# A change to a kernel

A Trainium2 kernel in Tile for eight cores. Each change is traced through the code before it is run; then its result is given, and at the end why.

## The inputs

From the reference program:

~~~python
D_MODEL = 2048
BATCH = 1
SEQ = 512
DEPTH = 2
HEAD_DIM = 128
N_MIX_HEADS = 8
GDN_QK_HEADS = 4
MIX_WIDTH = N_MIX_HEADS * HEAD_DIM
GDN_QK_WIDTH = GDN_QK_HEADS * HEAD_DIM
N_MEM = 256
MEM_HEADS = 4
MEM_WIDTH = MEM_HEADS * HEAD_DIM
CONV_WIDTH = 4
GDN_CHUNK = 64
SB_BLOCK = 128
SB_SUB = 32
PEER_HEADS = 4
PEER_NKEYS = 128
PEER_EXPERTS = PEER_NKEYS * PEER_NKEYS
PEER_QDIM = 256
PEER_HALF = PEER_QDIM // 2
PEER_HALF_TOPK = 16
PEER_TOPK = 8
PEER_BLOCK = 128
N_MIXERS = 2
N_GDN_LAYERS = (DEPTH + 1) // 2
N_SB_LAYERS = DEPTH // 2
DN_ALPHA = (2.0 * DEPTH) ** 0.25
DN_BETA = (8.0 * DEPTH) ** -0.25
LN_EPS = 1e-5
RMS_EPS = 1e-6
GDN_CONV_CH = 2 * GDN_QK_WIDTH + MIX_WIDTH
GDN_IN = 2 * GDN_QK_WIDTH + 2 * MIX_WIDTH + 2 * N_MIX_HEADS + MEM_WIDTH
SB_IN = 3 * MIX_WIDTH + MEM_WIDTH
kernel_name = 'hybrid_gdn_stickbreak_peer_deepnorm'
~~~

The reference program's inputs, by name, type and shape, before any split over the cores:

~~~text
x: bfloat16 [1, 512, 2048]
mem: bfloat16 [1, 256, 2048]
gdn_w_in: bfloat16 [1, 2048, 3600]
gdn_conv: bfloat16 [1, 4, 2048]
gdn_a_log: bfloat16 [1, 8]
gdn_dt_bias: bfloat16 [1, 8]
gdn_onorm: bfloat16 [1, 128]
sb_w_in: bfloat16 [1, 2048, 3584]
mem_w_kv: bfloat16 [2, 2048, 1024]
w_out: bfloat16 [2, 1536, 2048]
ln_mix_g: bfloat16 [2, 2048]
ln_mix_b: bfloat16 [2, 2048]
peer_w_q: bfloat16 [2, 2048, 1024]
peer_keys: bfloat16 [2, 2, 128, 128]
peer_u: bfloat16 [2, 16384, 2048]
peer_v: bfloat16 [2, 16384, 2048]
ln_ffn_g: bfloat16 [2, 2048]
ln_ffn_b: bfloat16 [2, 2048]
~~~

## The kernel

This version passes the check below. Parts that the changes do not touch are left out, as marked.

~~~python
import math
from concourse import mybir
import concourse.bass as bass
from concourse.kernels.custom_comms.mesh import tile_mesh_allgather_device, tile_mesh_alltoall_device
AX = ("core_a", "core_b", "hbm")
ALU = mybir.AluOpType
AF = mybir.ActivationFunctionType
F32 = mybir.dt.float32
BF = mybir.dt.bfloat16
U32 = mybir.dt.uint32
I32 = mybir.dt.int32
P = 128
RG = [list(range(8))]
ALPHA = 4.0 ** 0.25
NEG = -1.0e30
SCALE = 128.0 ** -0.5
# ... lines 17 to 22 stand in the diff
class K:
    pass
def kernel(tc, ins, outs):
    nc = tc.nc
    with (
        tc.tile_pool(name="const", bufs=1) as cp,
        tc.tile_pool(name="work", bufs=1) as wp,
        tc.tile_pool(name="psum", bufs=8, space=bass.MemoryType.PSUM) as pp,
    ):
        emit(tc, nc, ins, outs, cp, wp, pp)
def emit(tc, nc, ins, outs, cp, wp, pp):
    X = mybir.AxisListType.X
    nc.scalar.preload_act_table_set("natural_log_exp_and_others")
    def bank(dtype=F32, shape=None):
        n = 512 if dtype == F32 else 1024
        return pp.tile(shape or [P, n], dtype, name="bank")
    def slotA(shape, dtype=BF):
# ... lines 40 to 45 stand in the diff
    nc.gpsimd.memset(ident[:], 0.0)
    nc.gpsimd.affine_select(out=ident[:], in_=ident[:], pattern=[[-1, P]], compare_op=ALU.not_equal, fill=1.0, base=0, channel_multiplier=1)
    x_in = ins["x"]
    win = ins["gdn_w_in"]
    w0 = win[0]
    conv = ins["gdn_conv"]
    xt = [slotA([P, 2048]) for _ in range(4)]
    for t in range(4):
        nc.sync.dma_start(out=xt[t][:], in_=x_in[0, t * P:(t + 1) * P, :])
    spid = nc.sync.partition_id()
    sqh = spid // 2
    cw = gp.tile([13, P], BF, name="cw")
    nc.sync.dma_start(out=cw[0:4, :], in_=conv[0, :, bass.ds(sqh * 128, 128)])
    nc.sync.dma_start(out=cw[4:8, :], in_=conv[0, :, bass.ds(sqh * 128 + 512, 128)])
    nc.sync.dma_start(out=cw[8:12, :], in_=conv[0, :, bass.ds(spid * 128 + 1024, 128)])
    wba = gp.tile([P, 16, 32], BF, name="wba")
    nc.vector.memset(wba[:], 0.0)
    nc.scalar.dma_start(out=wba[:, :, 0:16], in_=w0[:, 3072:3088].rearrange("(k p) c -> p k c", p=P))
    nc.scalar.dma_start(out=cw[12:13, :], in_=ins["gdn_onorm"][0:1, :])
    alog = gp.tile([P, 2], BF, name="alog")
    nc.scalar.dma_start(out=alog[:, 0:1], in_=ins["gdn_a_log"][0].partition_broadcast(P))
    nc.scalar.dma_start(out=alog[:, 1:2], in_=ins["gdn_dt_bias"][0].partition_broadcast(P))
    def load_cols(b, src2d, off, ncols):
        nc.sync.dma_start(out=b[:], in_=src2d[:, bass.ds(off, ncols)].rearrange("(k p) c -> p k c", p=P))
        return b
# ... lines 71 to 85 stand in the diff
        for q in range(4):
            nc.sync.dma_start(out=b[q * 32:(q + 1) * 32, :], in_=x_in[0, bass.ds(spid * 64 + H * 32, 32), q * 512:(q + 1) * 512])
        xown.append(b)
    lnp = cp.tile([32, 512], BF, name="lnp")
    for i, nm in enumerate(["ln_mix_g", "ln_mix_b", "ln_ffn_g", "ln_ffn_b"]):
        nc.sync.dma_start(out=lnp[i * 8:(i + 1) * 8, :], in_=ins[nm][:, :].rearrange("l (h f) -> (l h) f", h=4))
    keys = gp.tile([P, 2, 2, P], BF, name="keys")
    nc.sync.dma_start(out=keys[:], in_=ins["peer_keys"][:, :, :, :].rearrange("l p n c -> n l p c"))
    def load_wqm(src, off, mk):
        r = []
        for i in range(4):
            b = mk(i)
            nc.sync.dma_start(out=b[:], in_=src[i * 512:(i + 1) * 512, off:off + 512].rearrange("(k p) c -> p k c", p=P))
            r.append(b)
        return r
    def load_wout(l, rng):
        r = []
        for i in rng:
            b = slotA([P, 2048])
            nc.sync.dma_start(out=b[:], in_=ins["w_out"][l, i * P:(i + 1) * P, :])
            r.append(b)
        return r
    def load_wpq(l, rng):
        r = []
        for i in rng:
            b = slotB([P, 2, 1024])
# ... lines 112 to 128 stand in the diff
    onesf = gconst("onesf", [P, P], F32, gp)
    nc.gpsimd.memset(onesf[:], 1.0)
    onesb = gconst("onesb", [P, P], BF, gp)
    nc.gpsimd.memset(onesb[:], 1.0)
    mstr = gconst("mstr", [P, P], BF)
    nc.gpsimd.memset(mstr[:], 0.0)
    nc.gpsimd.affine_select(out=mstr[:], in_=mstr[:], pattern=[[1, P]], compare_op=ALU.is_gt, fill=NEG, base=0, channel_multiplier=-1)
    minc = gconst("minc", [P, P], BF, gp)
    nc.gpsimd.memset(minc[:], 0.0)
    nc.gpsimd.affine_select(out=minc[:], in_=minc[:], pattern=[[1, P]], compare_op=ALU.is_ge, fill=NEG, base=0, channel_multiplier=-1)
# ... lines 139 to 163 stand in the diff
    ntri = gconst("ntri", [P, P], BF)
    nc.gpsimd.memset(ntri[:], -1.0)
    nc.gpsimd.affine_select(out=ntri[:], in_=ntri[:], pattern=[[-1, P]], compare_op=ALU.is_ge, fill=0.0, base=0, channel_multiplier=1)
    nones = gconst("nones", [P, P], BF)
    nc.gpsimd.memset(nones[:], -1.0)
    mul01 = gconst("mul01", [P, P], F32)
    nc.gpsimd.memset(mul01[:], 1.0)
    nc.gpsimd.affine_select(out=mul01[:], in_=mul01[:], pattern=[[1, P]], compare_op=ALU.is_gt, fill=0.0, base=0, channel_multiplier=-1)
    iota8 = gconst("iota8", [P, 8], F32)
    nc.gpsimd.iota(iota8[:], pattern=[[1, 8]], base=0, channel_multiplier=0, allow_small_or_imprecise_dtypes=True)
    epsl = gconst("epsl", [P, 4], F32)
    nc.vector.memset(epsl[:, 1:2], 1.0e-6)
    nc.vector.memset(epsl[:, 2:3], -0.5)
    nc.vector.memset(epsl[:, 3:4], 1.0)
    ppid = nc.tensor.partition_id()
    def evac(i, out, in_):
        if i % 2:
            nc.scalar.copy(out=out, in_=in_)
        else:
            nc.vector.tensor_copy(out, in_)
    man = tc.manual_schedule(engines={mybir.EngineType.PE})
    man.__enter__()
    xT = gp.tile([P, 16, 512], BF, name="xT")
    for t in range(4):
        for g in range(2):
# ... lines 189 to 203 stand in the diff
            kb = c * 4 + i
# ... lines 205 to 238 stand in the diff
    nc.scalar.activation(negA[:], alf[:, 0:1], AF.Exp)
    yy = gp.tile([P, 8], F32, name="yy")
    nc.vector.tensor_scalar(out=yy[:, 0:4], in0=bac[:, :, 1], scalar1=alf[:, 1:2], scalar2=None, op0=ALU.add)
    nc.vector.tensor_scalar(out=yy[:, 4:8], in0=bac[:, :, 0], scalar1=-1.0, scalar2=None, op0=ALU.mult)
    ga = gp.tile([P, 8], F32, name="ga")
    nc.scalar.activation(ga[:], yy[:], AF.Abs)
    nc.scalar.activation(ga[:], ga[:], AF.Exp, scale=-1.0)
    nc.scalar.activation(ga[:], ga[:], AF.Ln, bias=epsl[:, 3:4])
    spc = gp.tile([P, 8], F32, name="spc")
# ... lines 248 to 319 stand in the diff
            y = bank(F32, [P, 2, P])
            for i in range(2):
                nc.tensor.matmul(y[:, i, :], lhsT=Ul(l)[:, hf * 2 + i, :], rhs=(ident[:] if l == 0 else Pm[hf][:, i, :]), start=True, stop=True)
            z = gp.tile([P, 2, P], BF, name="invz", bufs=4)
            nc.vector.scalar_tensor_tensor(out=z[:], in0=y[:], scalar=-1.0, in1=id4[:], op0=ALU.mult, op1=ALU.add)
            zz.append(z)
        return zz
    def inv_pq(l, zz):
        for hf in range(2):
            z = zz[hf]
            if l == 0:
                Pm[hf] = z
                q0 = gp.tile([P, 2, P], BF, name="invq", bufs=4)
                nc.vector.tensor_tensor(out=q0[:], in0=id4[:], in1=Ul(0)[:, hf * 2:hf * 2 + 2, :], op=ALU.subtract)
# ... lines 334 to 342 left out
            qn = bank(F32, [P, 2, P])
            for i in range(2):
                nc.tensor.matmul(qn[:, i, :], lhsT=z[:, i, :], rhs=Qm[hf][:, i, :], start=True, stop=True)
            q1 = gp.tile([P, 2, P], BF, name="invq", bufs=4)
            evac(hf, q1[:], qn[:])
            Qm[hf] = q1
    fills = []
    def fill(k=1):
# ... lines 351 to 378 stand in the diff
        tk = bank(BF, [P, 4, P])
        for n in range(4):
            nc.tensor.transpose(tk[:, n, :], kh_[:, n, :], ident[:])
        nc.vector.tensor_tensor(out=VK[:, :, 128:256], in0=tk[:], in1=bc(1), op=ALU.mult)
        nc.vector.tensor_tensor(out=KA[:, :, 0:128], in0=tk[:], in1=bc(2), op=ALU.mult)
# ... lines 384 to 390 stand in the diff
    def f_kv(l, c):
        if c == 0:
# ... lines 393 to 415 stand in the diff
        for i in range(2):
            nc.tensor.matmul(ps[:, i, :], lhsT=Qm[hf][:, i, :], rhs=VK[:, hf * 2 + i, :], start=True, stop=True)
        for i in range(2):
            evac(i, uw[:, hf * 2 + i, :], ps[:, i, :])
    GT = gp.tile([P, 4, P], BF, name="pb2")
    AT = gp.tile([P, 4, P], BF, name="silu2")
    ops = bank(F32, [P, 4, P])
    S = [None] * 4
    bps = bank(F32, [P, 3, P])
    xps = {}
    def mk_x(n):
        ps = bank(F32, [P, 256])
        nc.tensor.matmul(ps[:], lhsT=uw[:, n, 128:256], rhs=KA[:, n, :], start=True, stop=True)
        if n < 3:
            nc.vector.scalar_tensor_tensor(out=AT[:, n, :], in0=ident[:], scalar=eexp[:, 3, n:n + 1], in1=ps[:, 0:128], op0=ALU.mult, op1=ALU.subtract)
        nc.vector.tensor_tensor(out=GT[:, n, :], in0=eqqg[:, 1, n, :], in1=ps[:, 128:256], op=ALU.subtract)
    def mk_s(n):
        nc.tensor.matmul(bps[:, n, :], lhsT=KA[:, n, 0:128], rhs=uw[:, n, 0:128], start=True, stop=(n == 0))
        if n > 0:
            nc.tensor.matmul(bps[:, n, :], lhsT=AT[:, n, :], rhs=S[n][:], start=False, stop=True)
        s_ = gp.tile([P, P], BF, name="state", bufs=3)
        nc.scalar.copy(out=s_[:], in_=bps[:, n, :])
        S[n + 1] = s_
    def mk_o(n):
        nc.tensor.matmul(ops[:, n, :], lhsT=uw[:, n, 0:128], rhs=KA[:, n, 128:256], start=True, stop=(n == 0))
        if n > 0:
            nc.tensor.matmul(ops[:, n, :], lhsT=S[n][:], rhs=GT[:, n, :], start=False, stop=True)
    mk_s(0)
    mk_x(1)
    mk_x(2)
    mk_o(0)
    mk_s(1)
    mk_x(3)
    mk_o(1)
# ... lines 450 to 463 stand in the diff
    nc.vector.tensor_tensor(out=oT[:].rearrange("p a b -> p (a b)"), in0=ot[:], in1=rst[:], op=ALU.mult)
    man.__exit__(None, None, None)
    kvall = cp.tile([P, 8, 2, 256], BF, name="kvall")
    tile_mesh_allgather_device(tc, kvall[:], kvmine[:], "R p l m -> S p R l m", replica_groups=RG)
    vmem = cp.tile([P, 2, 2, 4, P], BF, name="vmem")
    for l in range(2):
        ps = bank(BF, [P, 2, 4, P])
        for mt in range(2):
            for h in range(4):
                nc.tensor.transpose(ps[:, mt, h, :], kvall[:, 4 + h, l, mt * P:(mt + 1) * P], ident[:])
        evac(l, vmem[:, l], ps[:])
    keyT = cp.tile([P, 2, 2, P], BF, name="keyT")
    kps = bank(BF, [P, 4, P])
# ... lines 477 to 490 stand in the diff
        for j in range(2):
            nc.tensor.transpose(tp[:, j, :], qm[:, j * P:(j + 1) * P], ident[:])
        qmT = wp.tile([P, 2, P], BF, name="qmT", bufs=1)
        nc.scalar.copy(out=qmT[:], in_=tp[:])
        sp = bank(F32, [P, 2, 256])
        for j in range(2):
            for hh in range(2):
                nc.tensor.matmul(sp[hh * 64:(hh + 1) * 64, j, :], lhsT=qmT[:, j, hh * 64:(hh + 1) * 64], rhs=kvall[:, hh * 2 + j, l, :], start=True, stop=True)
        mx = wp.tile([P, 2], F32, name="mmx", bufs=1)
        nc.vector.tensor_reduce(out=mx[:], in_=sp[:], axis=X, op=ALU.max)
        nc.vector.tensor_scalar(out=mx[:], in0=mx[:], scalar1=-SCALE, scalar2=None, op0=ALU.mult)
        pe = wp.tile([P, 2, 256], F32, name="mpe", bufs=1)
        sm = wp.tile([P, 2], F32, name="msm", bufs=1)
        for j in range(2):
            nc.scalar.activation(pe[:, j, :], sp[:, j, :], AF.Exp, bias=mx[:, j:j + 1], scale=SCALE, accum_out=sm[:, j:j + 1])
        nc.vector.reciprocal(sm[:], sm[:])
        pb = wp.tile([P, 2, 256], BF, name="mpb", bufs=1)
        for j in range(2):
            nc.vector.tensor_scalar(out=pb[:, j, :], in0=pe[:, j, :], scalar1=sm[:, j:j + 1], scalar2=None, op0=ALU.mult)
        tq = bank(BF, [P, 2, 2, P])
        for mt in range(2):
            for j in range(2):
                nc.tensor.transpose(tq[:, mt, j, :], pb[:, j, mt * P:(mt + 1) * P], ident[:])
        pT = wp.tile([P, 2, 2, P], BF, name="mpT", bufs=1)
        nc.scalar.copy(out=pT[:], in_=tq[:])
        op = bank(F32, [P, 4, 64])
        for h in range(4):
            hh, j = h // 2, h % 2
            for mt in range(2):
                nc.tensor.matmul(op[:, h, :], lhsT=vmem[:, l, mt, h, :], rhs=pT[:, mt, j, hh * 64:(hh + 1) * 64], start=(mt == 0), stop=(mt == 1))
        om = wp.tile([P, 4, 64], BF, name="om", bufs=1)
        nc.vector.tensor_copy(om[:], op[:])
        return om
    def own_transpose(src):
        ps = bank(BF, [P, 4, P])
        for j in range(4):
            nc.tensor.transpose(ps[:, j, :], src[:, j * P:(j + 1) * P], ident[:])
        d = wp.tile([P, 4, 4, 32], BF, name="xTo", bufs=4)
        dv = d[:].rearrange("p j q t -> p j (q t)")
        nc.scalar.copy(out=dv[:, 0:2, :], in_=ps[:, 0:2, :])
        nc.vector.tensor_copy(dv[:, 2:4, :], ps[:, 2:4, :])
        return d
    def ln_params(i, l):
        r = []
        for w in (i, i + 1):
# ... lines 536 to 539 left out
            r.append(t)
        return r
    quadm = quad[:].rearrange("p a b -> p (a b)")
    def layernorm(xres, y, gb):
        g, b = gb
        r = wp.tile([P, 512], F32, name="lnr_", bufs=1)
        nc.vector.scalar_tensor_tensor(out=r[:], in0=xres[:], scalar=ALPHA, in1=y[:], op0=ALU.mult, op1=ALU.add)
# ... lines 547 to 551 left out
        ps = bank(F32, [P, 2])
# ... lines 553 to 565 left out
        ps = bank()
        for kb in list(range(8, 12)) + list(range(8)):
# ... lines 568 to 571 left out
    u_rows = ins["peer_u"][:, :, :].rearrange("l e d -> (l e) d")
    v_rows = ins["peer_v"][:, :, :].rearrange("l e d -> (l e) d")
    def peer_route(xo, xTo, wpq, l, st):
        qp = bank(F32, [P, 256])
        for kb in range(16):
# ... lines 577 to 598 left out
        cv = wp.tile([P, 8], F32, name="cv", bufs=2)
# ... lines 600 to 602 left out
        nc.vector.max_index(out=ci[:], in_max=cv[:], in_values=ch)
# ... lines 604 to 606 left out
        nc.vector.tensor_scalar(out=cij[:, 0, :], in0=ci[:], scalar1=3, scalar2=None, op0=ALU.logical_shift_right)
# ... lines 608 to 611 left out
        nc.vector.tensor_tensor(out=oh[:], in0=cif[:].unsqueeze(2).to_broadcast([P, 16, 8]),
                                in1=iota8[:].unsqueeze(1).to_broadcast([P, 16, 8]), op=ALU.is_equal)
        oh4 = oh[:].rearrange("p (a b) c -> p a b c", a=2)
        nc.vector.tensor_tensor(out=oh4, in0=oh4, in1=sif[:].unsqueeze(2).to_broadcast([P, 2, 8, 8]), op=ALU.mult)
        e2 = wp.tile([P, 2, 8], F32, name="e2s", bufs=2)
        nc.vector.tensor_reduce(out=e2[:].rearrange("p a b -> p (a b)"), in_=oh[:], axis=X, op=ALU.add)
        ef = wp.tile([P, 8], F32, name="ef", bufs=2)
        nc.vector.tensor_scalar(out=ef[:], in0=e2[:, 0, :], scalar1=128.0, scalar2=float(l * 16384), op0=ALU.mult, op1=ALU.add)
        idx = wp.tile([P, 8], U32, name="idx", bufs=2)
        nc.vector.tensor_tensor(out=idx[:], in0=ef[:], in1=e2[:, 1, :], op=ALU.add)
        xd = st["lp"].tile([P, 4, 512], BF, name="xa", bufs=2)
        for q in range(4):
            ps = bank()
            nc.tensor.matmul(ps[:], lhsT=sel4[:, q].rearrange("p a b -> p (a b)"), rhs=xo[:], start=True, stop=True)
            nc.scalar.copy(out=xd[:, q, :], in_=ps[:])
        nmx = wp.tile([P, 1], F32, name="nmx", bufs=2)
        nc.vector.tensor_scalar(out=nmx[:], in0=cv[:, 0:1], scalar1=-1.0, scalar2=None, op0=ALU.mult)
        ge = wp.tile([P, 8], F32, name="ge", bufs=2)
        gs = wp.tile([P, 1], F32, name="gs", bufs=2)
        nc.scalar.activation(ge[:], cv[:], AF.Exp, bias=nmx[:], accum_out=gs[:])
        nc.vector.reciprocal(gs[:], gs[:])
        nc.vector.tensor_scalar(out=ge[:], in0=ge[:], scalar1=gs[:], scalar2=None, op0=ALU.mult)
        return idx, ge, xd
    def gather(rows, idx, rng, slot):
        vs = []
        for s in rng:
            v = slot([P, 2048])
            nc.gpsimd.indirect_dma_start(v[:], None, rows, bass.IndirectOffsetOnAxis(ap=idx[:, s:s + 1], axis=0))
            vs.append(v)
        return vs
    def peer_act(us, ge, xd):
        hd = wp.tile([P, 8], F32, name="hd", bufs=2)
        xdf = xd[:].rearrange("p a b -> p (a b)")
        for s in range(8):
            j1 = wp.tile([P, 2048], BF, name="junk", bufs=2)
            if s % 4 == 2:
                nc.vector.tensor_tensor_reduce(out=j1[:], in0=us[s][:], in1=xdf, scale=1.0, scalar=0.0, op0=ALU.mult, op1=ALU.add, accum_out=hd[:, s:s + 1])
            else:
                nc.vector.tensor_tensor(out=j1[:], in0=us[s][:], in1=xdf, op=ALU.mult)
# ... lines 651 to 653 left out
        nc.vector.tensor_tensor(out=act[:], in0=act[:], in1=ge[:], op=ALU.mult)
        dg = wp.tile([P, 8, 32], BF, name="dg", bufs=2)
        nc.vector.tensor_tensor(out=dg[:], in0=hs32b[:].unsqueeze(1).to_broadcast([P, 8, 32]), in1=act[:].unsqueeze(2).to_broadcast([P, 8, 32]), op=ALU.mult)
        return dg
    def peer_sum(dg, vs):
        po = bank()
        for s in range(8):
# ... lines 661 to 668 stand in the diff
    with tc.tile_pool(name="late", bufs=1, reuse_waits="tile") as lp:
        layers(tc, nc, ins, outs, dict(locals()))
# ... lines 671 to 680 stand in the diff
    wqm1 = load_wqm(w1, 3072, lambda i: lp.tile([P, 4, 512], BF, name="wqm1%d" % i))
    ET = mybir.EngineType
    def mix_and_peer(xr, oall, om, wout, wpq, l, each):
        gb = ln_params(0, l)
        gb2 = ln_params(2, l)
        with tc.manual_schedule(engines={ET.PE, ET.DVE, ET.Activation, ET.Pool}):
            ys = [out_proj(oall, om, wout, H) for H in range(2)]
            xa_ = layernorm(xr[0], ys[0], gb)
            idx, ge, xd = peer_route(xa_, own_transpose(xa_), wpq, l, st)
            ua = gather(u_rows, idx, range(3), slotA)
            xb_ = layernorm(xr[1], ys[1], gb)
            ua += gather(u_rows, idx, range(3, 8), slotA)
            va = gather(v_rows, idx, range(4), slotA)
            idxb, geb, xdb = peer_route(xb_, own_transpose(xb_), wpq, l, st)
            va += gather(v_rows, idx, range(4, 8), slotB)
            ub = gather(u_rows, idxb, range(8), slotA)
            dg = peer_act(ua, ge, xd)
            vb = gather(v_rows, idxb, range(2), slotB)
            x2 = layernorm(xa_, peer_sum(dg, va), gb2)
            each(0, x2)
            vb += gather(v_rows, idxb, range(2, 8), slotB)
            dg = peer_act(ub, geb, xdb)
            each(2, None)
            x2 = layernorm(xb_, peer_sum(dg, vb), gb2)
            each(1, x2)
            each(3, None)
    x2, xTo, xas, pqkv = [], [], [], []
    def share(step, x):
        if step < 2:
            x2.append(x)
            t = own_transpose(x)
            xTo.append(t)
            xa = lp.tile([P, 8, 4, 4, 32], BF, name="xa", bufs=2)
            tile_mesh_allgather_device(tc, xa[:].rearrange("p r j q t -> p r (j q t)"), t[:].rearrange("p j q t -> p (j q t)"), "R p f -> S p R f", replica_groups=RG)
            xas.append(xa)
            return
        H = step - 2
        if H == 0:
            pqkv.extend(bank(F32, [P, 8, 2, 32]) for _ in range(3))
        for i in range(3):
            for kb in range(16):
                q, j = kb // 4, kb % 4
                nc.tensor.matmul(pqkv[i][:, :, H, :], lhsT=wsb[i][:, kb, :], rhs=xas[H][:, :, j, q, :], start=(kb == 0), stop=(kb == 15))
    mix_and_peer(xown, oall, om, wout0, wpq0, 0, share)
    probe = lp.tile([1, 64], BF, name="probe")
    pr = nc.sync.dma_start(out=probe[:, 0:32], in_=xas[1][0:1, 0, 0, 0, :])
    with tc.issue_after(pr.ins):
        wout1 = load_wout(1, range(12))
        wpq1 = load_wpq(1, range(8))
# ... lines 730 to 733 left out
    nc.scalar.activation(qT1[:], fl[0], AF.Copy, scale=SCALE)
    nc.vector.tensor_copy(kT1[:], fl[1])
    zps = []
    for j in range(4):
# ... lines 738 to 740 left out
        zps.append(z)
    nc.vector.tensor_copy(vT1[:], fl[2])
    vtp = bank(BF, [P, 4, P])
    for j in range(4):
        nc.tensor.transpose(vtp[:, j, :], vT1[:, j * P:(j + 1) * P], ident[:])
# ... lines 746 to 748 left out
    for j in range(4):
        n = 512 - 128 * j
        a = lp.tile([P, n], F32, name="sba%d" % j)
        nc.scalar.activation(a[:], zps[j][:, 0:n], AF.Abs)
        aa.append(a)
        shi.append(lp.tile([P, n], BF, name="shi%d" % j))
        slo.append(lp.tile([P, n], BF, name="slo%d" % j))
        att.append(lp.tile([P, n], BF, name="att%d" % j))
    for j in range(4):
        nc.scalar.activation(aa[j][:], aa[j][:], AF.Exp, scale=-1.0)
    for j in range(4):
        n = 512 - 128 * j
        a = aa[j]
        nc.scalar.activation(a[:], a[:], AF.Ln, bias=epsl[:, 3:4])
        nc.vector.scalar_tensor_tensor(out=a[:], in0=zps[j][:, 0:n], scalar=0.0, in1=a[:], op0=ALU.max, op1=ALU.add)
        nc.vector.tensor_tensor(out=a[:, 0:128], in0=a[:, 0:128], in1=mul01[:], op=ALU.mult)
        nc.vector.tensor_copy(shi[j][:], a[:])
        nc.gpsimd.tensor_tensor(out=slo[j][:], in0=a[:], in1=shi[j][:], op=ALU.subtract)
    for j in range(3, -1, -1):
        n = 512 - 128 * j
        z = zps[j]
        nc.tensor.matmul(z[:, 0:128], lhsT=ident[:], rhs=mstr[:], start=False, stop=False, skip_group_check=True)
        for part in (shi, slo):
            for jj in range(3, j, -1):
                o = (jj - j) * 128
                nc.tensor.matmul(z[:, o:n], lhsT=nones[:], rhs=part[jj][:], start=False, stop=False, skip_group_check=True)
            nc.tensor.matmul(z[:, 0:n], lhsT=ntri[:], rhs=part[j][:], start=False, stop=(part is slo), skip_group_check=True)
        nc.scalar.activation(att[j][:], z[:, 0:n], AF.Exp)
    ops = bank()
    for j in range(4):
# ... lines 779 to 785 stand in the diff
    def finish(step, x):
        if step >= 2:
            return
        fin = lp.tile([P, 8, 512], BF, name="xa", bufs=2)
        tile_mesh_allgather_device(tc, fin[:], x[:], "R p f -> S p R f", replica_groups=RG)
        for q in range(4):
            nc.sync.dma_start(out=ov[:, :, step, q * 512:(q + 1) * 512], in_=fin[q * 32:(q + 1) * 32, :, :])
    mix_and_peer(x2, oall, om, wout1, wpq1, 1, finish)
~~~

## The check

Each version is built for the chip and then run in the instruction-level simulator with its race detector on. The run must end, and the outputs must be finite and agree with the reference within bounds. A version can fail by a data race, a semaphore race, a deadlock, NaN or inf, wrong values, a read of memory that it has not written, or a refusal by the build. The simulator fills memory that was never written with NaN and refuses most reads of bytes that still belong to an earlier tile. Tile gives a tile its slot at its first write; tiles of one tag take their slots in the order in which the code first writes them, while other ready work may be reordered; a deadlock over slots is found when the kernel is built.

## Change 1, to the kernel above

~~~diff
--- before.py
+++ after.py
@@ -17,6 +17,7 @@
 def input_shard_spec():
     return {
         "mem_w_kv": (None, None, AX),
+        "mem": (None, AX, None),
         "gdn_a_log": (None, AX),
         "gdn_dt_bias": (None, AX),
     }
@@ -40,6 +41,7 @@
         return wp.tile(shape, dtype, name="sa", bufs=12)
     def slotB(shape, dtype=BF):
         return wp.tile(shape, dtype, name="sb", bufs=8)
+    probe0 = cp.tile([1, 32], BF, name="probe0")
     gdn_cm = tc.tile_pool(name="gdn", bufs=1)
     gp = gdn_cm.__enter__()
     ident = cp.tile([P, P], BF, name="ident")
@@ -71,15 +73,8 @@
     wk_ = load_cols(slotA([P, 16, 128]), w0, sqh * 128 + 512, 128)
     wq_ = load_cols(slotA([P, 16, 128]), w0, sqh * 128, 128)
     wv_ = load_cols(slotA([P, 16, 128]), w0, spid * 128 + 1024, 128)
-    wz_ = load_cols(slotA([P, 16, 128]), w0, spid * 128 + 2048, 128)
-    memr = [slotA([P, 2048]) for _ in range(2)]
-    for t in range(2):
-        nc.sync.dma_start(out=memr[t][:], in_=ins["mem"][0, t * P:(t + 1) * P, :])
-    wkv = []
-    for l in range(2):
-        b = slotB([P, 16, P])
-        nc.sync.dma_start(out=b[:], in_=ins["mem_w_kv"][l].rearrange("(k p) c -> p k c", p=P))
-        wkv.append(b)
+    memr = gp.tile([32, 2048], BF, name="Ul")
+    nc.scalar.dma_start(out=memr[:], in_=ins["mem"][0, :, :])
     xown = []
     for H in range(2):
         b = wp.tile([P, 512], BF, name="xres", bufs=4)
@@ -112,17 +107,8 @@
             nc.sync.dma_start(out=b[:], in_=ins["peer_w_q"][l, i * 256:(i + 1) * 256, :].rearrange("(k p) c -> p k c", p=P))
             r.append(b)
         return r
-    wqm0 = load_wqm(w0, 3088, lambda i: slotB([P, 4, 512]))
-    memT = [gp.tile([P, 8, 256], BF, name="memT%d" % i) for i in range(2)]
-    wout0 = load_wout(0, range(8))
-    wpq0 = load_wpq(0, range(2))
-    wout0 += load_wout(0, range(8, 12))
-    wpq0 += load_wpq(0, range(2, 8))
     def gconst(name, shape, dtype, pool=cp):
         return pool.tile(shape, dtype, name=name)
-    identf = gconst("identf", [P, P], F32, gp)
-    nc.gpsimd.memset(identf[:], 0.0)
-    nc.gpsimd.affine_select(out=identf[:], in_=identf[:], pattern=[[-1, P]], compare_op=ALU.not_equal, fill=1.0, base=0, channel_multiplier=1)
     trif = gconst("trif", [P, P], F32, gp)
     nc.gpsimd.memset(trif[:], 1.0)
     nc.gpsimd.affine_select(out=trif[:], in_=trif[:], pattern=[[1, P]], compare_op=ALU.is_ge, fill=0.0, base=0, channel_multiplier=-1)
@@ -139,25 +125,6 @@
     id4 = gconst("id4", [P, 2, P], BF, gp)
     for n in range(2):
         nc.gpsimd.tensor_copy(id4[:, n, :], ident[:])
-    ia = gp.tile([P, P], I32, name="th", bufs=2)
-    ib = gp.tile([P, P], I32, name="th", bufs=2)
-    nc.gpsimd.iota(ia[:], pattern=[[1, P]], base=0, channel_multiplier=0)
-    nc.gpsimd.iota(ib[:], pattern=[[0, P]], base=0, channel_multiplier=1)
-    nc.vector.tensor_tensor(out=ia[:], in0=ia[:], in1=ib[:], op=ALU.bitwise_xor)
-    lmask = gconst("lmask", [P, 7, P], BF, gp)
-    for l in range(7):
-        nc.vector.tensor_scalar(out=ib[:], in0=ia[:], scalar1=l, scalar2=None, op0=ALU.logical_shift_right)
-        nc.vector.tensor_scalar(out=lmask[:, l, :], in0=ib[:], scalar1=1, scalar2=None, op0=ALU.is_equal)
-    hs32 = gconst("hs32", [P, 32], F32)
-    nc.vector.tensor_tensor(out=hs32[:], in0=ident[:, 0:32], in1=ident[:, 32:64], op=ALU.add)
-    nc.vector.tensor_tensor(out=hs32[:], in0=hs32[:], in1=ident[:, 64:96], op=ALU.add)
-    nc.vector.tensor_tensor(out=hs32[:], in0=hs32[:], in1=ident[:, 96:128], op=ALU.add)
-    hs32b = gconst("hs32b", [P, 32], BF)
-    nc.vector.tensor_copy(hs32b[:], hs32[:])
-    quad = gconst("quad", [P, 4, 32], F32)
-    nc.vector.tensor_scalar(out=quad[:], in0=hs32[:].unsqueeze(1).to_broadcast([P, 4, 32]), scalar1=0.25, scalar2=None, op0=ALU.mult)
-    sel4 = gconst("sel4", [P, 4, 4, 32], BF)
-    nc.gpsimd.tensor_copy(sel4[:], ident[:].rearrange("p (q t) -> p q t", q=4).unsqueeze(2).to_broadcast([P, 4, 4, 32]))
     selh = gconst("selh", [32, 8, 4, 32], BF)
     nc.gpsimd.memset(selh[:], 0.0)
     nc.gpsimd.affine_select(out=selh[:], in_=selh[:], pattern=[[-4, 8], [-1, 4], [0, 32]], compare_op=ALU.not_equal, fill=1.0, base=0, channel_multiplier=1)
@@ -189,15 +156,46 @@
             ps = bank(BF, [P, 8, P])
             for j in range(8):
                 nc.tensor.transpose(ps[:, j, :], xt[t][:, (g * 8 + j) * P:(g * 8 + j + 1) * P], ident[:])
-            evac(t * 2 + g, xT[:, g * 8:(g + 1) * 8, t * P:(t + 1) * P], ps[:])
+            evac(g if t < 3 else 0, xT[:, g * 8:(g + 1) * 8, t * P:(t + 1) * P], ps[:])
     cps = bank(BF, [P, 13])
     nc.tensor.transpose(cps[:], cw[:], ident[0:13, 0:13])
     cwT = gp.tile([P, 13], F32, name="cwT")
     nc.vector.tensor_copy(cwT[:], cps[:])
     onh = cwT[:, 12:13]
-    diag = gp.tile([P, 12, P], BF, name="diag")
+    diag = slotB([P, 12, P])
     for i in [4, 5, 6, 7, 0, 1, 2, 3, 8, 9, 10, 11]:
         nc.gpsimd.tensor_scalar(out=diag[:, i, :], in0=ident[:], scalar1=cwT[:, i:i + 1], scalar2=0.0, op0=ALU.mult, op1=ALU.add)
+    mps = bank(BF, [P, 16, 32])
+    for j in range(16):
+        nc.tensor.transpose(mps[:, j, :], memr[:, j * P:(j + 1) * P], ident[0:32, 0:32])
+    memTs = gp.tile([P, 16, 32], BF, name="memTs")
+    nc.vector.tensor_copy(memTs[:], mps[:])
+    memT = gp.tile([P, 8, 16, 32], BF, name="memT")
+    tile_mesh_allgather_device(tc, memT[:].rearrange("p r k m -> p r (k m)"), memTs[:].rearrange("p k m -> p (k m)"), "R p f -> S p R f", replica_groups=RG)
+    gpid = nc.gpsimd.partition_id()
+    xo64 = slotB([P, 16, 64])
+    nc.gpsimd.tensor_copy(xo64[:], xT[:, :, bass.ds(gpid * 64, 64)])
+    pr0 = nc.sync.dma_start(out=probe0[:], in_=xo64[0:1, 0, 0:32])
+    with tc.issue_after(pr0.ins):
+        wkv = []
+        for l in range(2):
+            b = slotB([P, 16, P])
+            nc.sync.dma_start(out=b[:], in_=ins["mem_w_kv"][l].rearrange("(k p) c -> p k c", p=P))
+            wkv.append(b)
+        wz_ = load_cols(slotA([P, 16, 128]), w0, spid * 128 + 2048, 128)
+        wqm0 = load_wqm(w0, 3088, lambda i: slotB([P, 4, 512]))
+        wout0 = load_wout(0, range(12))
+        wpq0 = load_wpq(0, range(8))
+    hs32 = gconst("hs32", [P, 32], F32)
+    nc.vector.tensor_tensor(out=hs32[:], in0=ident[:, 0:32], in1=ident[:, 32:64], op=ALU.add)
+    nc.vector.tensor_tensor(out=hs32[:], in0=hs32[:], in1=ident[:, 64:96], op=ALU.add)
+    nc.vector.tensor_tensor(out=hs32[:], in0=hs32[:], in1=ident[:, 96:128], op=ALU.add)
+    hs32b = gconst("hs32b", [P, 32], BF)
+    nc.vector.tensor_copy(hs32b[:], hs32[:])
+    quad = gconst("quad", [P, 4, 32], F32)
+    nc.vector.tensor_scalar(out=quad[:], in0=hs32[:].unsqueeze(1).to_broadcast([P, 4, 32]), scalar1=0.25, scalar2=None, op0=ALU.mult)
+    sel4 = gconst("sel4", [P, 4, 4, 32], BF)
+    nc.gpsimd.tensor_copy(sel4[:], ident[:].rearrange("p (q t) -> p q t", q=4).unsqueeze(2).to_broadcast([P, 4, 4, 32]))
     ba_ps = bank()
     for i in range(4):
         for c in range(4):
@@ -205,34 +203,38 @@
             nc.tensor.matmul(ba_ps[c * 32:(c + 1) * 32, :], lhsT=wba[:, kb, :], rhs=xT[:, kb, :], start=(i == 0), stop=(i == 3))
     ba = gp.tile([P, 512], F32, name="KA")
     nc.scalar.copy(out=ba[:], in_=ba_ps[:])
-    def proj(w, ps=None, rng=range(16)):
-        ps = ps or bank()
+    def proj(w, ps, rng=range(16)):
         for kb in rng:
             nc.tensor.matmul(ps[:], lhsT=w[:, kb, :], rhs=xT[:, kb, :], start=(kb == 0), stop=(kb == 15))
-        return ps
-    def silu(y, out):
-        e = gp.tile([P, 512], F32, name="th", bufs=2)
+    def silu(y, out=None):
+        e = gp.tile([P, 512], F32, name="th", bufs=3)
         nc.scalar.activation(e[:], y[:], AF.Exp, scale=-1.0)
         nc.vector.tensor_scalar(out=e[:], in0=e[:], scalar1=1.0e18, scalar2=None, op0=ALU.min)
         nc.scalar.activation(e[:], e[:], AF.Ln, bias=epsl[:, 3:4])
         nc.scalar.activation(e[:], e[:], AF.Exp, scale=-1.0)
+        out = e[:] if out is None else out
         nc.vector.tensor_tensor(out=out, in0=e[:], in1=y[:], op=ALU.mult)
+        return out
     def padded(ps, i):
         pb = gp.tile([P, 515], BF, name="pb%d" % i)
         nc.gpsimd.memset(pb[:, 0:3], 0.0)
         nc.scalar.copy(out=pb[:, 3:515], in_=ps[:])
         return pb
-    def conv_silu(pb, i):
+    def conv(pb, i):
         cv = bank()
         for tap in range(4):
             nc.tensor.matmul(cv[:], lhsT=diag[:, i * 4 + tap, :], rhs=pb[:, tap:tap + 512], start=(tap == 0), stop=(tap == 3))
-        s2 = gp.tile([P, 4, P], BF, name="silu%d" % i)
-        silu(cv, s2[:].rearrange("p a b -> p (a b)"))
-        return s2
-    pbk = padded(proj(wk_), 1)
+        return cv
+    psk = bank()
+    proj(wk_, psk)
+    pbk = padded(psk, 1)
     bac = bank(F32, [P, 4, 2])
     for n in range(4):
         nc.tensor.matmul(bac[:, n, :], lhsT=ba[:, n * P:(n + 1) * P], rhs=hs32[:, bass.DynSlice(ppid, 2, step=8)], start=True, stop=True)
+    psq = bank()
+    proj(wq_, psq, range(3))
+    cvk = conv(pbk, 1)
+    sk = silu(cvk)
     alf = gp.tile([P, 2], F32, name="alf")
     nc.vector.tensor_copy(alf[:], alog[:])
     negA = gp.tile([P, 1], F32, name="negA")
@@ -248,72 +250,91 @@
     nc.vector.scalar_tensor_tensor(out=spc[:], in0=yy[:], scalar=0.0, in1=ga[:], op0=ALU.max, op1=ALU.add)
     gcol = gp.tile([P, 4], F32, name="gcol")
     nc.vector.tensor_scalar(out=gcol[:], in0=spc[:, 0:4], scalar1=negA[:], scalar2=-1.0, op0=ALU.mult, op1=ALU.mult)
-    ecol = gp.tile([P, 4, 4], F32, name="ecol")
-    nc.vector.tensor_scalar(out=ecol[:, 0, :], in0=spc[:, 4:8], scalar1=-1.0, scalar2=None, op0=ALU.mult)
-    psq = proj(wq_)
+    proj(wq_, psq, range(3, 14))
+    colps = bank(F32, [P, 8])
+    nc.tensor.matmul(colps[:, 0:4], lhsT=trif[:], rhs=gcol[:], start=True, stop=True)
+    nc.tensor.matmul(colps[:, 4:8], lhsT=onesf[:], rhs=gcol[:], start=True, stop=True)
+    proj(wq_, psq, range(14, 16))
     pbq = padded(psq, 0)
-    colps = bank(F32, [P, 16])
-    nc.tensor.matmul(colps[:, 8:12], lhsT=trif[:], rhs=gcol[:], start=True, stop=True)
-    nc.tensor.matmul(colps[:, 12:16], lhsT=onesf[:], rhs=gcol[:], start=True, stop=True)
-    gg = gp.tile([P, 8], F32, name="gg")
-    nc.vector.tensor_copy(gg[:], colps[:, 8:16])
-    gcum = gg[:, 0:4]
-    glast = gg[:, 4:8]
-    kh_ = conv_silu(pbk, 1)
-    psv = proj(wv_, rng=range(8))
-    qh_ = conv_silu(pbq, 0)
-    proj(wv_, psv, range(8, 16))
-    pbv = padded(psv, 2)
-    ssq = gp.tile([P, 2, 4, P], BF, name="ssq")
-    lnr = gp.tile([P, 8], F32, name="lnr")
-    def sqnorm(i, src):
-        nc.vector.tensor_tensor(out=ssq[:, i], in0=src[:], in1=src[:], op=ALU.mult)
+    lc = gp.tile([P, 12], F32, name="lc")
+    nc.vector.tensor_copy(lc[:, 4:12], colps[:])
+    gcum = lc[:, 4:8]
+    nc.vector.tensor_tensor(out=lc[:, 0:4], in0=gcum, in1=spc[:, 4:8], op=ALU.subtract)
+    parts = [gp.tile([P, 8], BF, name="part%d" % i) for i in range(3)]
+    rem = gp.tile([P, 8], F32, name="rem")
+    nc.vector.tensor_copy(parts[0][:], lc[:, 0:8])
+    nc.vector.tensor_tensor(out=rem[:], in0=lc[:, 0:8], in1=parts[0][:], op=ALU.subtract)
+    nc.vector.tensor_copy(parts[1][:], rem[:])
+    nc.vector.tensor_tensor(out=parts[2][:], in0=rem[:], in1=parts[1][:], op=ALU.subtract)
+    ngc = gp.tile([P, 4], F32, name="ngc")
+    nc.vector.tensor_scalar(out=ngc[:], in0=gcum, scalar1=-1.0, scalar2=None, op0=ALU.mult)
+    def row_bcast(col0, mask):
+        r = bank(F32, [P, 4, P])
         for n in range(4):
-            nc.tensor.matmul(colps[:, i * 4 + n:i * 4 + n + 1], lhsT=ssq[:, i, n, :], rhs=onesb[:, 0:1], start=True, stop=True)
-        s = slice(i * 4, i * 4 + 4)
-        nc.scalar.activation(lnr[:, s], colps[:, s], AF.Ln, bias=epsl[:, 1:2])
-        nc.vector.tensor_scalar(out=lnr[:, s], in0=lnr[:, s], scalar1=-0.5, scalar2=None, op0=ALU.mult)
-    sqnorm(1, kh_)
-    acol = gp.tile([P, 2, 4], F32, name="acol")
-    bs = gp.tile([P, 4], F32, name="bs")
-    t4 = gp.tile([P, 4], F32, name="t4")
-    nc.vector.tensor_tensor(out=t4[:], in0=lnr[:, 4:8], in1=spc[:, 4:8], op=ALU.subtract)
-    nc.vector.tensor_tensor(out=acol[:, 0, :], in0=t4[:], in1=gcum, op=ALU.add)
-    nc.vector.tensor_tensor(out=bs[:], in0=lnr[:, 4:8], in1=gcum, op=ALU.subtract)
+            for i in range(3):
+                nc.tensor.matmul(r[:, n, :], lhsT=parts[i][:, col0 + n:col0 + n + 1].to_broadcast([P, P]), rhs=ident[:], start=(i == 0), stop=(i == 2 and mask is None))
+            if mask is not None:
+                nc.tensor.matmul(r[:, n, :], lhsT=ident[:], rhs=mask[:], start=False, stop=True)
+        return r
+    def decay(r):
+        e = wp.tile([P, 4, P], F32, name="junk", bufs=2)
+        for n in range(4):
+            nc.scalar.activation(e[:, n, :], r[:, n, :], AF.Exp, bias=ngc[:, n:n + 1])
+        return e
+    def normed(s, i, post):
+        sq = gp.tile([P, 512], BF, name="ssq%d" % i)
+        nc.scalar.activation(sq[:], s, AF.Square)
+        ps = bank()
+        nc.tensor.matmul(ps[:], lhsT=onesb[:], rhs=sq[:], start=True, stop=True)
+        rn = gp.tile([P, 512], F32, name="th", bufs=3)
+        nc.scalar.activation(rn[:], ps[:], AF.Ln, bias=epsl[:, 1:2])
+        nc.scalar.activation(rn[:], rn[:], AF.Exp, scale=-0.5)
+        d = gp.tile([P, 4, P], BF, name="silu%d" % i)
+        nc.vector.scalar_tensor_tensor(out=d[:].rearrange("p a b -> p (a b)"), in0=s, scalar=post, in1=rn[:], op0=ALU.mult, op1=ALU.mult)
+        return d
+    psv = bank()
+    proj(wv_, psv, range(1))
+    kh_ = normed(sk, 1, 1.0)
+    r1 = row_bcast(0, mstr)
+    e1 = decay(r1)
+    proj(wv_, psv, range(1, 4))
     g1 = bank(F32, [P, 4, P])
     for n in range(4):
         nc.tensor.matmul(g1[:, n, :], lhsT=kh_[:, n, :], rhs=kh_[:, n, :], start=True, stop=True)
-    r1 = bank(F32, [P, 4, P])
-    for n in range(4):
-        nc.tensor.matmul(r1[:, n, :], lhsT=acol[:, 0, n:n + 1].to_broadcast([P, P]), rhs=identf[:], start=True, stop=False)
-        nc.tensor.matmul(r1[:, n, :], lhsT=ident[:], rhs=mstr[:], start=False, stop=True)
-    e1 = wp.tile([P, 4, P], F32, name="junk", bufs=2)
-    for n in range(4):
-        nc.scalar.activation(e1[:, n, :], r1[:, n, :], AF.Exp, bias=bs[:, n:n + 1])
     U = gp.tile([P, 4, P], BF, name="pb1")
     nc.vector.tensor_tensor(out=U[:], in0=e1[:], in1=g1[:], op=ALU.mult)
+    cvq = conv(pbq, 0)
+    proj(wv_, psv, range(4, 9))
     Ula = gp.tile([P, 7, 4, P], BF, name="Ul")
     def Ul(l):
         return Ula[:, l]
+    ia = gp.tile([P, P], I32, name="th", bufs=3)
+    ib = gp.tile([P, P], I32, name="th", bufs=3)
+    nc.gpsimd.iota(ia[:], pattern=[[1, P]], base=0, channel_multiplier=0)
+    nc.gpsimd.iota(ib[:], pattern=[[0, P]], base=0, channel_multiplier=1)
+    nc.vector.tensor_tensor(out=ia[:], in0=ia[:], in1=ib[:], op=ALU.bitwise_xor)
+    lmask = gconst("lmask", [P, 7, P], BF, gp)
+    for l in range(7):
+        nc.vector.tensor_scalar(out=ib[:], in0=ia[:], scalar1=l, scalar2=None, op0=ALU.logical_shift_right)
+        nc.vector.tensor_scalar(out=lmask[:, l, :], in0=ib[:], scalar1=1, scalar2=None, op0=ALU.is_equal)
     for l in range(7):
         eng = nc.vector if l < 4 else nc.gpsimd
         eng.tensor_tensor(out=Ul(l), in0=U[:], in1=lmask[:, l:l + 1, :].to_broadcast([P, 4, P]), op=ALU.mult)
-    sqnorm(0, qh_)
-    nc.vector.tensor_tensor(out=ecol[:, 1, :], in0=t4[:], in1=gcum, op=ALU.add)
-    nc.vector.tensor_tensor(out=ecol[:, 2, :], in0=bs[:], in1=glast, op=ALU.add)
-    nc.vector.tensor_copy(ecol[:, 3, :], glast)
+    ecol = gp.tile([P, 4, 4], F32, name="ecol")
+    nc.gpsimd.tensor_scalar(out=ecol[:, 0, :], in0=spc[:, 4:8], scalar1=-1.0, scalar2=0.0, op0=ALU.mult, op1=ALU.add)
+    nc.gpsimd.tensor_copy(ecol[:, 1, :], lc[:, 0:4])
+    nc.gpsimd.tensor_tensor(out=ecol[:, 2, :], in0=lc[:, 8:12], in1=gcum, op=ALU.subtract)
+    nc.gpsimd.tensor_copy(ecol[:, 3, :], lc[:, 8:12])
     eexp = gp.tile([P, 4, 4], F32, name="eexp")
     nc.scalar.activation(eexp[:], ecol[:], AF.Exp)
-    nc.vector.scalar_tensor_tensor(out=acol[:, 1, :], in0=lnr[:, 0:4], scalar=math.log(SCALE), in1=gcum, op0=ALU.add, op1=ALU.add)
-    vh_ = conv_silu(pbv, 2)
-    zps = proj(wz_)
-    def mem_tr(t, g):
-        ps = bank(BF, [P, 8, P])
-        for j in range(8):
-            nc.tensor.transpose(ps[:, j, :], memr[t][:, (g * 8 + j) * P:(g * 8 + j + 1) * P], ident[:])
-        evac(1, memT[g][:, :, t * P:(t + 1) * P], ps[:])
     Pm = [None, None]
     Qm = [None, None]
+    def qm_mm(ps, lhs, wqm, rng):
+        for kb in rng:
+            for c in range(2):
+                for H in range(2):
+                    o = c * 64 + H * 32
+                    nc.tensor.matmul(ps[o:o + 32, :], lhsT=lhs(H, kb), rhs=wqm[kb // 4][:, kb % 4, c * 256:(c + 1) * 256], start=(kb == 0), stop=(kb == 15))
     def inv_y(l):
         zz = []
         for hf in range(2):
@@ -351,28 +372,37 @@
         for _ in range(k):
             if fills:
                 fills.pop(0)()
-    r2 = bank(F32, [P, 4, P])
-    g2 = bank(F32, [P, 4, P])
     eqqg = gp.tile([P, 2, 4, P], F32, name="eqqg")
     KA = gp.tile([P, 4, 256], BF, name="KA")
     VK = gp.tile([P, 4, 256], BF, name="VK")
+    env = {}
+    def f_qn():
+        env["qn"] = normed(silu(cvq), 0, SCALE)
     def f_r2():
-        for n in range(4):
-            nc.tensor.matmul(r2[:, n, :], lhsT=acol[:, 1, n:n + 1].to_broadcast([P, P]), rhs=identf[:], start=True, stop=True)
+        r2 = row_bcast(4, None)
         nc.scalar.activation(eqqg[:, 0], r2[:], AF.Exp)
-        nc.gpsimd.tensor_tensor(out=eqqg[:, 1], in0=qh_[:], in1=eqqg[:, 0], op=ALU.mult)
+    def f_r3():
+        env["e2"] = decay(row_bcast(4, minc))
     def f_g2():
+        qh_ = env["qn"]
+        g2 = bank(F32, [P, 4, P])
         for n in range(4):
             nc.tensor.matmul(g2[:, n, :], lhsT=kh_[:, n, :], rhs=qh_[:, n, :], start=True, stop=True)
-    def f_r3():
-        e2 = wp.tile([P, 4, P], F32, name="junk", bufs=2)
-        r3 = bank(F32, [P, 4, P])
-        for n in range(4):
-            nc.tensor.matmul(r3[:, n, :], lhsT=acol[:, 1, n:n + 1].to_broadcast([P, P]), rhs=identf[:], start=True, stop=False)
-            nc.tensor.matmul(r3[:, n, :], lhsT=ident[:], rhs=minc[:], start=False, stop=True)
-        for n in range(4):
-            nc.scalar.activation(e2[:, n, :], r3[:, n, :], AF.Exp, bias=bs[:, n:n + 1])
-        nc.vector.tensor_tensor(out=KA[:, :, 128:256], in0=e2[:], in1=g2[:], op=ALU.mult)
+        nc.gpsimd.tensor_tensor(out=eqqg[:, 1], in0=qh_[:], in1=eqqg[:, 0], op=ALU.mult)
+        nc.vector.tensor_tensor(out=KA[:, :, 128:256], in0=env["e2"][:], in1=g2[:], op=ALU.mult)
+    def f_v(a, b):
+        proj(wv_, psv, range(a, b))
+    def f_cv():
+        pbv = padded(psv, 2)
+        env["cvv"] = pbv
+    def f_cv2():
+        cv = conv(env["cvv"], 2)
+        vh = gp.tile([P, 4, P], BF, name="silu2")
+        silu(cv, vh[:].rearrange("p a b -> p (a b)"))
+        env["vh"] = vh
+    zps = bank()
+    def f_z(a, b):
+        proj(wz_, zps, range(a, b))
     def bc(i):
         return eexp[:, i, :].unsqueeze(2).to_broadcast([P, 4, P])
     def f_tk():
@@ -384,7 +414,7 @@
     def f_tv():
         tv = bank(BF, [P, 4, P])
         for n in range(4):
-            nc.tensor.transpose(tv[:, n, :], vh_[:, n, :], ident[:])
+            nc.tensor.transpose(tv[:, n, :], env["vh"][:, n, :], ident[:])
         nc.vector.tensor_tensor(out=VK[:, :, 0:128], in0=tv[:], in1=bc(0), op=ALU.mult)
     kvmine = gp.tile([P, 2, 256], BF, name="kvmine")
     kvps = {}
@@ -393,23 +423,38 @@
             kvps[l] = bank(F32, [P, 256])
         ps = kvps[l]
         for kb in range(c * 8, c * 8 + 8):
-            nc.tensor.matmul(ps[:], lhsT=wkv[l][:, kb, :], rhs=memT[kb // 8][:, kb % 8, :], start=(kb == 0), stop=(kb == 15))
+            nc.tensor.matmul(ps[:], lhsT=wkv[l][:, kb, :], rhs=memT[:, :, kb, :], start=(kb == 0), stop=(kb == 15))
         if c == 1:
             evac(1, kvmine[:, l, :], ps[:])
+    qmp = bank(F32, [P, 256])
+    def f_qm(a, b):
+        qm_mm(qmp, lambda H, kb: xo64[:, kb, H * 32:(H + 1) * 32], wqm0, range(a, b))
     z2 = gp.tile([P, 512], F32, name="z2")
     zz = inv_y(0)
     inv_pq(0, zz)
-    fills += [f_r2, f_g2, f_tk, f_r3, f_tv,
-              lambda: mem_tr(0, 0), lambda: mem_tr(1, 0), lambda: mem_tr(0, 1), lambda: mem_tr(1, 1)]
-    fills += [lambda l=l, c=c: f_kv(l, c) for l in range(2) for c in range(2)]
-    fill(1)
+    proj(wv_, psv, range(9, 12))
+    plan = [
+        [lambda: f_v(12, 16), f_qn],
+        [f_cv, f_r3],
+        [f_r2, f_tk],
+        [f_cv2],
+        [f_g2, lambda: f_kv(0, 0)],
+        [lambda: f_kv(0, 1)],
+        [lambda: f_kv(1, 0)],
+        [lambda: f_kv(1, 1), f_tv],
+        [lambda: f_z(0, 4)],
+        [lambda: f_z(4, 8)],
+        [lambda: f_z(8, 12)],
+        [lambda: f_z(12, 16)],
+    ]
     for l in range(1, 7):
         zz = inv_y(l)
-        if l == 2:
-            silu(zps, z2[:])
-        fill(1)
+        for f in plan[2 * l - 2]:
+            f()
         inv_pq(l, zz)
-        fill(1)
+        for f in plan[2 * l - 1]:
+            f()
+    silu(zps, z2[:])
     uw = gp.tile([P, 4, 256], BF, name="uw")
     for hf in range(2):
         ps = bank(F32, [P, 2, 256])
@@ -450,14 +495,15 @@
     mk_s(2)
     mk_o(2)
     mk_o(3)
+    f_qm(0, 16)
     osq = gp.tile([P, 512], BF, name="pb0")
     ofl = ops[:].rearrange("p a b -> p (a b)")
     nc.scalar.activation(osq[:], ofl, AF.Square)
     sps = bank()
     nc.tensor.matmul(sps[:], lhsT=onesb[:], rhs=osq[:], start=True, stop=True)
-    ot = gp.tile([P, 512], F32, name="th", bufs=2)
+    ot = gp.tile([P, 512], F32, name="th", bufs=3)
     nc.vector.scalar_tensor_tensor(out=ot[:], in0=z2[:], scalar=onh, in1=ofl, op0=ALU.mult, op1=ALU.mult)
-    rst = gp.tile([P, 512], F32, name="th", bufs=2)
+    rst = gp.tile([P, 512], F32, name="th", bufs=3)
     nc.scalar.activation(rst[:], sps[:], AF.Ln, bias=epsl[:, 1:2], scale=1.0 / 128)
     nc.scalar.activation(rst[:], rst[:], AF.Exp, scale=-0.5)
     oT = wp.tile([P, 8, 64], BF, name="oT", bufs=1)
@@ -477,14 +523,7 @@
     for i in range(4):
         nc.tensor.transpose(kps[:, i, :], keys[:, i // 2, i % 2, :], ident[:])
     nc.vector.tensor_copy(keyT[:].rearrange("c l p n -> c (l p) n"), kps[:])
-    def mem_attention(xTo, wqm, l):
-        ps = bank(F32, [P, 256])
-        for kb in range(16):
-            q, j = kb // 4, kb % 4
-            for c in range(2):
-                for H in range(2):
-                    o = c * 64 + H * 32
-                    nc.tensor.matmul(ps[o:o + 32, :], lhsT=xTo[H][:, j, q, :], rhs=wqm[kb // 4][:, kb % 4, c * 256:(c + 1) * 256], start=(kb == 0), stop=(kb == 15))
+    def mem_attention(ps, l):
         qm = wp.tile([P, 256], BF, name="qm", bufs=1)
         nc.scalar.copy(out=qm[:], in_=ps[:])
         tp = bank(BF, [P, 2, P])
@@ -661,8 +700,7 @@
             for q in range(4):
                 nc.tensor.matmul(po[q * 32:(q + 1) * 32, :], lhsT=dg[:, s, :], rhs=vs[s][:, q * 512:(q + 1) * 512], start=(s == 0), stop=(s == 7))
         return po
-    xTo = [own_transpose(xown[H]) for H in range(2)]
-    om = mem_attention(xTo, wqm0, 0)
+    om = mem_attention(qmp, 0)
     oall = wp.tile([P, 8, 64], BF, name="oall", bufs=1)
     tile_mesh_alltoall_device(tc, oall[:], oT[:], replica_groups=RG)
     gdn_cm.__exit__(None, None, None)
@@ -671,10 +709,10 @@
 def layers(tc, nc, ins, outs, env):
     (lp, wp, bank, slotA, slotB, oall, om, wout0, wpq0, xown, ident, mstr, ntri, nones, mul01, epsl,
      load_cols, load_wqm, load_wout, load_wpq, spid, out_proj, ln_params, layernorm, own_transpose,
-     peer_route, gather, u_rows, v_rows, peer_act, peer_sum, mem_attention) = [env[k] for k in (
+     peer_route, gather, u_rows, v_rows, peer_act, peer_sum, mem_attention, qm_mm) = [env[k] for k in (
         "lp wp bank slotA slotB oall om wout0 wpq0 xown ident mstr ntri nones mul01 epsl "
         "load_cols load_wqm load_wout load_wpq spid out_proj ln_params layernorm own_transpose "
-        "peer_route gather u_rows v_rows peer_act peer_sum mem_attention").split()]
+        "peer_route gather u_rows v_rows peer_act peer_sum mem_attention qm_mm").split()]
     st = {"lp": lp}
     w1 = ins["sb_w_in"][0]
     wsb = [load_cols(lp.tile([P, 16, 128], BF, name="wsb%d" % i), w1, spid * 128 + 1024 * i, 128) for i in range(3)]
@@ -779,7 +817,9 @@
         nc.tensor.matmul(ops[:, 128 * j:512], lhsT=v1[:, j, :], rhs=att[j][:], start=(j == 0), stop=(j == 3))
     oT = wp.tile([P, 8, 64], BF, name="oT", bufs=1)
     nc.vector.tensor_copy(oT[:].rearrange("p a b -> p (a b)"), ops[:])
-    om = mem_attention(xTo, wqm1, 1)
+    qmp = bank(F32, [P, 256])
+    qm_mm(qmp, lambda H, kb: xTo[H][:, kb % 4, kb // 4, :], wqm1, range(16))
+    om = mem_attention(qmp, 1)
     oall = wp.tile([P, 8, 64], BF, name="oall", bufs=1)
     tile_mesh_alltoall_device(tc, oall[:], oT[:], replica_groups=RG)
     ov = outs[0][0, :, :].rearrange("(r h t) f -> t r h f", h=2, t=32)
~~~

### Trace

1. Hunks in order.
 - Spec: `mem` is sharded on its row axis.
 - `probe0`: new tile in `cp`.
 - Loads: `wz_` and `wkv` move; `memr` becomes one [32, 2048] tile of tag "Ul" in `gp`.
 - Early weight loads and `identf` go; masks and `hs32` to `sel4` move later.
 - xT evacuation engines change; `diag` moves to tag "sb"; `mps`, `memTs`, `memT`, an allgather, `xo64` and the probe DMA are new; the weight loads now sit under `issue_after`.
 - `proj`, `silu`, `conv` change; tag "th" grows to 3.
 - Decay: `lc`, `parts`, `ngc`, `row_bcast`, `decay`, `normed` replace `acol`, `bs`, `lnr`.
 - Fills become `plan`; `qm_mm` and `qmp` are split from `mem_attention`.
 - `layers` unpacks `qm_mm` and calls it.

2. Memory rows. With `(None, AX, None)` each of eight cores holds 256/8 = 32 rows, and `memr` is [32, 2048]. `nc.tensor.transpose(mps[:, j, :], memr[:, j * P:(j + 1) * P], ident[0:32, 0:32])` gives [128, 32] for j = 0, 7, 15. That is 16·32·2 = 1024 bytes, one bank, with even runs. After the gather, `memT[:, :, kb, :]` is 8 ranks of 32 rows, 256 columns in rank order. The output is `ps[:]` [P, 256] while the operand is [P, 8, 32]: would a shape check object? The element counts agree at 256, and the printed lines show no check of dimension lists. A small doubt about the builder remains.

3. Tag "Ul" has one slot: `memr`, then `Ula` of 7168 bytes. The last readers of `memr` are the 16 transposes, which precede every `Ul(l)` in PE order. The slot frees without needing anything later.

4. Tag "sb", 8 slots, first writes: `diag`, `xo64`, `wkv` ×2, `wqm0` ×4 make 8. Then `wpq0` ×8 needs all of them freed: `diag` by `f_cv2`, `wkv` by `f_kv`, `xo64` and `wqm0` by `f_qm(0, 16)`. Does any of those readers need `wpq0`? No, it serves `peer_route`.
 Tag "sa", 12 slots: `xt` ×4, wk, wq, wv, `wz_`, then `wout0` ×12. Four fit; eight wait for `xt`, wk, wq, wv and finally `wz_`, freed by `f_z(12, 16)`. Could a blocked SP load stand before something those readers need? `wkv`, `wz_` and `wqm0` precede `wout0` and `wpq0` in the block, and all fit at once. The gather of `memT` is written before them and needs only `memTs`. Its body is not printed. A scheduler that gives a slot only after the releasing reader is placed must already have placed `f_kv`, hence `memT`. No cycle appears.

5. Probe chain. `pr0` reads `xo64[0:1, 0, 0:32]`, written by GpSimd from `xT[:, :, bass.ds(gpid * 64, 64)]`. The operands are in SBUF, and the largest offset, 7·64 + 64 = 512, is in bounds. `probe0` is [1, 32] and matches. `load_wqm`, `load_wout` and `load_wpq` are defined above the block.

6. Tag "th", 3 slots: e of `cvk` (kept as `sk`), rn of k, `ia`, then `ib`, which waits for `sk`. `sk`'s last reader is the multiply in `normed(sk, 1, 1.0)`, earlier in code. Next e of `cvq` waits for rn of k, and rn of q waits for `ia`, freed after the seven mask steps. Each wait points backward.

7. PSUM, 8 banks, PE in fixed order. `psq` lives from its first three matmuls until `padded(psq, 0)`; beside it stand `cvk`, `bac`, `colps`, all emptied by Vector or Scalar without later PE work. Next `psv` and `cvq` are long-lived, with `r1`, `g1` and two `y` transient. In the middle trip, l = 3, `f_kv(0, 0)` opens one bank that `f_kv(0, 1)` closes one plan entry later. At the end `zps`, `ops`, `bps`, `qmp`, one x bank and `sps` make six. `zps` and `qmp` are created early but first written in `f_z(0, 4)` and `f_qm`, so they hold nothing before. No eight-bank cycle.

8. Accumulation flags. `psv` ranges are 0–1, 1–4, 4–9, 9–12, 12–16: start at 0, stop at 15, none missed. `zps` takes 0–4 through 12–16. In `row_bcast` each n starts with i = 0 and finishes before n + 1 starts, so the bits cleared in the shared bank belong to finished groups. `qm_mm` keeps four groups open in one bank, at partitions 0, 32, 64, 96; the Trainium skill's PSUM page says clearing goes by bank and 32-partition quadrant, so they are independent.

9. Decay arithmetic. Columns of `lc`: 0–3 gcum − sp, 4–7 gcum, 8–11 glast. Three bf16 parts summed in fp32 recover about 24 bits, and a broadcast column against `ident` gives the row. `e1` = exp(gcum_i − sp_i + mask − gcum_j). The old row and bias also held the k norm twice; `kh_` is now normalised, and `g1` takes it twice. `f_r2` gives exp(gcum); the q norm and SCALE moved into `normed(silu(cvq), 0, SCALE)`. The `ecol` rows are −sp, gcum − sp, glast − gcum, glast: the old rows less the norm. `normed` sums squares over partitions with `onesb`, the head dimension, with the same 1e-6. Are values masked before exp? `mstr` and `minc` enter the matmul, so nothing overflows.

10. Order of names. `env["qn"]` (plan 0) precedes `f_g2` (plan 4); `e2` (plan 1) and `eqqg[:, 0]` (plan 2) precede it as well. `env["cvv"]` (plan 1) precedes `f_cv2` (plan 3), and `vh` precedes `f_tv` (plan 7). Indices 2l − 2 and 2l − 1 run 0 to 11, twelve entries. `f_tk` uses `eexp`, written before the loop. AT reuses "silu2" after `f_tv`'s transposes; GT reuses "pb2" after the v convolution.

11. Legality. GpSimd's operands `ecol`, `lc`, `spc`, `eqqg`, `xT` and `xo64` all lie in SBUF. Vector takes at most one PSUM input in `silu`, U and KA. `silu` with `out` None writes e in place, element for element. Square, Ln and Exp already served `osq` and the rest.

12. Layer 1 queries: the old code used `xTo[H][:, j, q, :]` with q = kb // 4, j = kb % 4; the new lambda is identical. In layer 0, `xo64[:, kb, H * 32:...]` holds tokens id·64 + H·32, the rows of `xown`. `qm_mm` is local to `emit`, so `dict(locals())` carries it. Was `identf` or `lnr` needed in left-out lines? `identf` lay in `gp`, closed before `layers`; those lines cannot be checked further.

13. Space: `diag` (3072) and `identf` (512) leave `gp`; "th" adds 2048, `memTs` 1024, `lc` and the parts little. `memT` stays 8192 bytes. There is no real growth.

14. Weighing: no fault was found. The riskiest new access is the gathered `memT` read in `f_kv`, closed by the gather being written before the matmuls of `f_kv` that read it and by the rank order matching the sharded rows. The remaining doubts are the unprinted gather and the operand shape of step 2. A pass is forecast.

Verdict before the run: it passes the check (chance of passing: 79 in 100).

### Result

The version passed the check.

## Why change 1 passed

A near version deadlocked:

~~~text
concourse.bass_interp.DeadlockException: Deadlock detected!
Tile sb_374 (needed by I-375, InstDMACopy from kernel.py::107) is waiting for a slot of tag 'sb' (without tag= or offset=, a tile's tag is its name) of pool 'work' (bufs=8); all of that tag's slots are held by sb_334, sb_336, sb_338, sb_340, sb_366, sb_368, sb_370, sb_372.
If the tiles on a line above must be live at the same time, raise bufs= for their tag or give some of them another tag.
Core 0, ins I-377, InstDMACopy from kernel.py::107 deadlocked waiting for instruction I-375, InstDMACopy from kernel.py::107 to start in instruction I-377
[cut]
~~~

From that version to this one:

~~~diff
--- before.py
+++ after.py
@@ -173,5 +173,8 @@
     memT = gp.tile([P, 8, 16, 32], BF, name="memT")
     tile_mesh_allgather_device(tc, memT[:].rearrange("p r k m -> p r (k m)"), memTs[:].rearrange("p k m -> p (k m)"), "R p f -> S p R f", replica_groups=RG)
-    pr0 = nc.sync.dma_start(out=probe0[:], in_=memTs[0:1, 0, :])
+    gpid = nc.gpsimd.partition_id()
+    xo64 = slotB([P, 16, 64])
+    nc.gpsimd.tensor_copy(xo64[:], xT[:, :, bass.ds(gpid * 64, 64)])
+    pr0 = nc.sync.dma_start(out=probe0[:], in_=xo64[0:1, 0, 0:32])
     with tc.issue_after(pr0.ins):
         wkv = []
@@ -325,7 +328,4 @@
     eexp = gp.tile([P, 4, 4], F32, name="eexp")
     nc.scalar.activation(eexp[:], ecol[:], AF.Exp)
-    gpid = nc.gpsimd.partition_id()
-    xo64 = slotB([P, 16, 64])
-    nc.gpsimd.tensor_copy(xo64[:], xT[:, :, bass.ds(gpid * 64, 64)])
     Pm = [None, None]
     Qm = [None, None]
~~~

The easiest place to break is tag "sb" with `bufs=8`. Tiles of one tag are first written in code order (a stated Tile rule). In the passing version the order is `diag`, `xo64`, two `wkv`, four `wqm0`, making 8, then eight `wpq0`. The line that keeps it right is `nc.gpsimd.tensor_copy(xo64[:], xT[:, :, bass.ds(gpid * 64, 64)])`, placed before the loads. `f_qm(0, 16)` reads `xo64` and `wqm0`, so every slot that `wpq0` waits for can be freed without any `wpq0`.

In the near version `xo64` was first written after `eexp`, behind all eight `wpq0`. Line 107 is the `peer_w_q` load. The held tiles are likely four `wqm0` (sb_334 to sb_340) and four `wpq0` (sb_366 to sb_372); `diag` and both `wkv` were already freed, and sb_374 is the fifth `wpq0`. It needs a `wqm0` slot, which only `f_qm` releases. `f_qm` needs `xo64`, whose slot comes after all `wpq0`: a cycle. The message prints the held slots and line 107; the names `wqm0` and `wpq0` and the `xo64` link come from the code. The near version's probe read `memTs`, so the loads did not wait for `xo64`.

The trace in hindsight. The forecast was right. Step 4 decided it: it listed `xo64` second among the "sb" first writes, named `f_qm(0, 16)` as the reader that frees `xo64` and `wqm0`, and found that no freeing reader needs `wpq0`. It did not ask what happens if `xo64` comes later, and step 14 ranked the gathered `memT` read as riskiest instead. Checked numbers hold apart from two loose ones that change nothing. Step 5 calls 512 the largest offset, but the largest offset is 448 and 512 is the end of that slice. The six banks of step 7 are only an upper bound: `mk_o(3)` needs the last reads of `bps` and of the x bank done before `f_qm` writes `qmp`. The pass settles step 2's doubt, since the build accepted the [P, 8, 32] operand against `ps[:]`. The gather's body and the left-out lines in steps 4 and 12 were not printed; the pass shows no failure there in the simulator, and nothing about the chip.

To carry over. When loads or other first writes of a shared tag move, list that tag's first writes in code order and check that every reader which frees a slot has its own operands from that tag written before the tiles waiting for that slot.
